# A change to a kernel

A Trainium2 kernel in raw Bass. Each change is traced through the code before it is run; then its result is given, and at the end why.

## The inputs

From the reference program:

~~~python
D_MODEL = 1024
BATCH = 1
SEQ = 512
DEPTH = 2
HEAD_DIM = 64
D_MIX = D_MODEL
D_FF = 2816
PLE_DIM = 256
ROPE_THETA = 10000.0
LN_EPS = 1e-5
RMS_EPS = 1e-6
NEG_INF = -1e30
LOG_FLOOR = 1e-30
ATTN_QBLK = 128
NSA_WIDTH = D_MIX // 4
NSA_HEADS = NSA_WIDTH // HEAD_DIM
NSA_KV = 1
CMP_LEN = 32
CMP_STRIDE = 16
CMP_HID = 256
SEL_BLOCK = 64
SEL_TOPN = 16
SEL_FORCE = 1e4
NSA_WINDOW = 512
NSA_QBLK = SEL_BLOCK
SWA_WIDTH = D_MIX // 4
SWA_HEADS = SWA_WIDTH // HEAD_DIM
SWA_KV = 2
SWA_WINDOW = 128
HGRN_WIDTH = D_MIX // 2
HGRN_HEADS = 4
HGRN_DIM = HGRN_WIDTH // HGRN_HEADS
HGRN_CHUNK = 64
N_IN = (NSA_WIDTH + 6 * NSA_KV * HEAD_DIM + 3 * NSA_HEADS
        + SWA_WIDTH + 2 * SWA_KV * HEAD_DIM + 4 * HGRN_WIDTH)
kernel_name = 'hybrid_nsa_swa_hgrn2_macaron_deepnorm'
_drawn_inputs = setup_inputs
def setup_inputs(seed: int = 0) -> dict:
    key = jax.random.key(seed)
    ks = jax.random.split(key, 20)
    f32 = jnp.float32
    beta = (8.0 * DEPTH) ** -0.25
    def nrm(k, shape, scale):
        return jax.random.normal(k, shape, f32) * scale
    return {
        'x': nrm(ks[0], (BATCH, SEQ, D_MODEL), 1.0),
        'p': nrm(ks[1], (DEPTH, BATCH, SEQ, PLE_DIM), 1.0),
        'ln_g': 1.0 + nrm(ks[2], (DEPTH, 3, D_MODEL), 0.02),
        'ln_b': nrm(ks[3], (DEPTH, 3, D_MODEL), 0.02),
        'ffn_w_gu': nrm(ks[4], (DEPTH, 2, D_MODEL, 2 * D_FF), D_MODEL ** -0.5),
        'ffn_w_down': nrm(ks[5], (DEPTH, 2, D_FF, D_MODEL), beta * D_FF ** -0.5),
        'w_in': nrm(ks[6], (DEPTH, D_MODEL, N_IN), D_MODEL ** -0.5),
        'w_out': nrm(ks[7], (DEPTH, D_MIX, D_MODEL), beta * D_MIX ** -0.5),
        'cmp_pos': nrm(ks[8], (DEPTH, CMP_LEN, HEAD_DIM), 0.1),
        'cmp_k_w1': nrm(ks[9], (DEPTH, CMP_LEN * HEAD_DIM, CMP_HID), (CMP_LEN * HEAD_DIM) ** -0.5),
        'cmp_k_w2': nrm(ks[10], (DEPTH, CMP_HID, HEAD_DIM), CMP_HID ** -0.5),
        'cmp_v_w1': nrm(ks[11], (DEPTH, CMP_LEN * HEAD_DIM, CMP_HID), (CMP_LEN * HEAD_DIM) ** -0.5),
        'cmp_v_w2': nrm(ks[12], (DEPTH, CMP_HID, HEAD_DIM), CMP_HID ** -0.5),
        'swa_sinks': nrm(ks[13], (DEPTH, SWA_HEADS), 0.5),
        'hgrn_lb_raw': nrm(ks[14], (DEPTH, HGRN_WIDTH), 0.1),
        'hgrn_norm_g': 1.0 + nrm(ks[15], (DEPTH, HGRN_WIDTH), 0.02),
        'ple_w': nrm(ks[16], (DEPTH, PLE_DIM, D_MODEL), beta * PLE_DIM ** -0.5),
        'ple_gate_w': nrm(ks[17], (DEPTH, D_MODEL, D_MODEL), D_MODEL ** -0.5),
        'ple_gate_b': nrm(ks[18], (DEPTH, D_MODEL), 0.02),
    }
def setup_inputs(seed=0):
    import zlib
    import numpy as np
    out = dict(_drawn_inputs(seed))
    spreads = {}
    factors = {'cmp_pos': 7.947,
     'cmp_k_w1': 4.628,
     'cmp_k_w2': 4.836,
     'swa_sinks': 8.0,
     'hgrn_lb_raw': 4.548,
     'hgrn_norm_g': 8.0,
     'ple_gate_b': 8.0}
    for name, (base, spread) in spreads.items():
        noise = np.random.default_rng([zlib.crc32(name.encode()), seed]).standard_normal(out[name].shape)
        drawn = base * np.exp(spread * noise) if base else spread * noise
        out[name] = __import__('jax').numpy.asarray(drawn.astype(out[name].dtype))
    for name, factor in factors.items():
        out[name] = (out[name] * factor).astype(out[name].dtype)
    return out
~~~

## The kernel

This version passes the check below. Parts that the changes do not touch are left out, as marked.

~~~python
from contextlib import ExitStack
import numpy as np
import concourse.bass as bass
from concourse import mybir
F32 = mybir.dt.float32
F32R = mybir.dt.float32r
ALU = mybir.AluOpType
ACT = mybir.ActivationFunctionType
AX = mybir.AxisListType
P = 128
D_MODEL, SEQ, DEPTH, D_FF, PLE_DIM = 1024, 512, 2, 2816, 256
HEAD_DIM, NSA_HEADS, SWA_HEADS, HGRN_HEADS = 64, 4, 4, 4
CMP_LEN, CMP_STRIDE, CMP_HID = 32, 16, 256
N_CMP = (SEQ - CMP_LEN) // CMP_STRIDE + 1
DT = D_MODEL // P
FT = D_FF // P
QT = SEQ // P
# ... lines 18 to 28 left out
T_Q, T_CMP, T_SLC, T_WIN, T_GATE, T_SQ, T_SK, T_SV, T_HQ, T_HF, T_HI, T_HG = 0, 2, 3, 4, 5, 6, 8, 9, 10, 14, 18, 22
C_ID, C_ROT, C_DUP, C_ROTDUP, C_BAND, C_CAUSAL, C_CMP = (P * k for k in range(7))
C_MASK = C_BAND
NC = 32
C_HG = C_CMP + QT * NC
# ... lines 34 to 46 left out
        for half in (0, 64):
# ... lines 48 to 59 left out
        same = (s // (2 * m)) == (t // (2 * m))
# ... lines 61 to 66 left out
def build(nc, x, p, ln_g, ln_b, ffn_w_gu, ffn_w_down, w_in, w_out, cmp_pos, cmp_k_w1, cmp_k_w2, cmp_v_w1,
          cmp_v_w2, swa_sinks, hgrn_lb_raw, hgrn_norm_g, ple_w, ple_gate_w, ple_gate_b, consts_d, rope_d, out):
    with ExitStack() as whole:
        def place(at, name, shape, dt=F32):
            tile = nc.alloc_sbuf_tensor_at(name, shape, dt, offset=at[0])
            at[0] += 4 * int(np.prod(shape[1:]))
            at[0] += -at[0] % 32
            assert at[0] <= SBUF_END
            return tile
        ps = whole.enter_context(nc.psum_tensor("banks", [P, 8, 512], F32))
        low = [SBUF_BEGIN]
        ident = place(low, "ident", [P, P])
        mean_w = place(low, "mean_w", [P, P])
        mask_r = place(low, "mask_r", [P, C_HG - C_MASK], F32R)
        ident_r = place(low, "ident_r", [P, P], F32R)
# ... lines 82 to 97 left out
        SIZE = {"y_raw": (2, 4, 2), "y_ok": DT, "m0_mm": 1, "squared": DT, "sq_used": DT - 1, "acc": DT - 2,
                "mean_mm": 1, "sq_mm": 1, "d2_out": 1, "v_out": 1, "r_out": 1, "scaled": DT, "affine": DT, "x_hi": DT, "x_lo": DT,
                "gate_done": FT, "h_done": FT, "h_hi": FT, "h_lo": FT,
                "p_in": 16 * QT, "p_turned": PT_, "p_hi": PT_, "p_lo": PT_, "e_act": DT, "e_done": DT,
                "misc_in": 16 * 4, "aux_in": 16 * 3, "rope_in": 16 * 2, "made": 4, "out_act": 13, "out_dve": 13,
                "a0": 4, "d0": 4, "a1": 4, "d1": 4, "d2": 4, "p2": 4, "a2": 4, "d3": 4, "c_mm": 16, "att_done": 16,
                "b4_mm": 17, "b4_out": 17, "st_mm": 12, "st_out": 12, "pv_done": 16, "o_raw": 4, "sq_done": 4, "ms_mm": 4,
                "ms_out": 4, "rs_act": 4, "o_done": 4, "pos_turned": 1, "pos_out": 1, "blk_zero": 1, "blk_done": 2,
# ... lines 106 to 114 stand in the diff
            sems[name] = nc.alloc_semaphore(name)
        raw_in = [nc.alloc_semaphore(f"raw_in{k}") for k in range(RAW)]
        def upto(name, i, n):
            size = SIZE[name]
            if isinstance(size, int):
                return sems[name], size * i + n
            return sems[name], (i // len(size)) * sum(size) + sum(size[:i % len(size)]) + n
        steps = {"dve": 0, "act": 0}
        def then(eng, which, ins):
            ins.then_inc(sems[f"{which}_step"], 1)
            steps[which] += 1
            eng.wait_ge(sems[f"{which}_step"], steps[which])
        def piece_of(w, layer, k0, kt, c0, n=P):
            return w[layer].rearrange("(t p) n -> p t n", p=P)[:, k0:k0 + kt, c0:c0 + n]
        stream, split_at, first_of, cmp_at = [], [], {}, {}
        def add(src, kt, n=P, split=True, cmp=None):
            if split:
                split_at.append(len(stream))
            stream.append((src, kt, n, len(split_at) - 1 if split else None, cmp))
        DOWN = ((0, 8), (8, 8), (16, 6))
        for layer in range(DEPTH):
# ... lines 136 to 172 left out
        def load_piece(sp, c):
            src, kt, n, _n, _cmp = stream[c]
            if c >= RAW:
# ... lines 176 to 178 left out
                else:
                    sp.wait_ge(sems["cmp_mm"], cmp + 1)
            sp.dma_start(raw_view(c), src).then_inc(raw_in[c % RAW], 16)
# ... lines 182 to 185 left out
        def split_hi(act, n):
# ... lines 187 to 192 left out
            act.activation(part_view(whi, n), raw_view(c).rearrange("p k n -> p (k n)"), ACT.Copy).then_inc(sems["hi_done"], 1)
# ... lines 194 to 205 left out
        def multiply(pe, n, bank, hi, lo, first=True, last=True, ks=None, ready=None, finish=True):
            kt = stream[split_at[n]][1]
            ks = range(kt) if ks is None else ks
            pe.wait_ge(sems["lo_done"], n + 1)
            slot = n % SPLIT
            for i, k in enumerate(ks):
                if ready:
                    ready(k)
                mm = three(pe, ps[:, bank, :], whi[:, slot, k, :], wlo[:, slot, k, :], hi(k), lo(k),
                           first and i == 0, last and i == len(ks) - 1)
            if finish:
                mm.then_inc(sems["mm_done"], 1)
        def multiply_first(pe, n, banks, version):
            for u in range(3):
                pe.wait_ge(sems["lo_done"], n + u + 1)
            for k in range(DT + 1):
# ... lines 222 to 227 left out
                if k:
                    pe.wait_ge(*upto("x_lo", version, k))
                    for u in range(3):
                        slot = (n + u) % SPLIT
                        mm = pe.matmul(ps[:, banks[u], :], whi[:, slot, k - 1, :], xlo[:, k - 1, :], start=False, stop=(k == DT))
                        if k == DT:
                            mm.then_inc(sems["mm_done"], 1)
# ... lines 235 to 243 left out
        def m0_pe(pe, i, tiles):
            for j in range(tiles):
                pe.wait_ge(*upto("y_raw", i, j + 1))
                mm = pe.matmul(ps[:, 6, :], mean_w[:], xT[:, j, :], start=(j == 0), stop=(j == tiles - 1))
            mm.then_inc(sems["m0_mm"], 1)
        def norm_act(act, i, version, between):
# ... lines 250 to 254 left out
            act.activation(shift[:], shift[:], ACT.Exp, scale=-0.5).then_inc(sems["r_out"], 1)
            for j in range(DT):
# ... lines 257 to 259 left out
                act.activation(xhi[:, j, :], xT[:, j, :], ACT.Identity, bias=b, scale=g).then_inc(sems["x_hi"], 1)
                act.activation(xT[:, j, :], xT[:, j, :], ACT.Identity, bias=b, scale=g).then_inc(sems["affine"], 1)
# ... lines 262 to 309 left out
        def ffn_pe(pe, layer, half):
# ... lines 311 to 317 left out
            for j in range(DT):
                for part, (k0, kt) in enumerate(DOWN):
# ... lines 320 to 329 left out
                    if (j, part) == (3, 0) and half:
                        pe.wait_ge(*upto("p_in", layer, 16 * QT))
                        for k in range(PT_):
                            for t in range(QT):
                                mm = pe.transpose(ps[:, 2 + k, t * P:(t + 1) * P], pin[:, t, k * P:(k + 1) * P], ident[:])
# ... lines 335 to 454 left out
        E_BANK, G_BANK = (0, 1, 2, 6, 7, 0, 4, 5), (3, 4, 5, 1, 2, 3, 6, 7)
        def embed_pe(pe, layer, at_, tiles):
# ... lines 457 to 461 left out
            for j in tiles:
# ... lines 463 to 465 left out
                for k in range(PT_):
                    mm = three(pe, ps[:, E_BANK[j], :], hi[:, k, m * P:(m + 1) * P], lo[:, k, m * P:(m + 1) * P],
                               phi[:, k, :], plo[:, k, :], k == 0, k == PT_ - 1)
            if tiles[-1] == whole_[-1]:
                mm.then_inc(sems["mm_done"], 1)
        def turn_out(pe, layer, tiles):
            for j in tiles:
                pe.wait_ge(*upto("e_done", layer, max(j + 1, 6)))
                if j >= 4:
                    pe.wait_ge(*upto("emptied", 1, j - 3))
                for t in range(QT):
                    mm = pe.transpose(ps[:, j % 4, t * P:(t + 1) * P], xT[:, j, t * P:(t + 1) * P], ident[:])
                mm.then_inc(sems["turned"], 1)
# ... lines 479 to 497 left out
        def ple_act(act, layer):
# ... lines 499 to 506 left out
            def x_high(j):
                act.wait_ge(sems["mm_done"], n0 + 11)
                act.wait_ge(*upto("e_done", layer, max(j + 1, 6)))
                act.activation(xhi[:, j, :], xT[:, j, :], ACT.Copy).then_inc(sems["x_hi"], 1)
# ... lines 511 to 565 left out
        at_m = [low[0]]
        proj = place(at_m, "proj", [P, 22, SEQ])
        lev = place(at_m, "lev", [P, 2 * LEVELS, SEQ])
        hmask = place(at_m, "hmask", [P, (LEVELS + 1) * P])
        rotm = place(at_m, "rotm", [P, 3 * P])
        reset = place(at_m, "reset", [P, SEQ])
        lsp = place(at_m, "lsp", [P, SEQ])
        lsg = place(at_m, "lsg", [P, SEQ])
        karg = place(at_m, "karg", [P, SEQ])
        logf = place(at_m, "logf", [P, SEQ])
        cum = place(at_m, "cum", [P, SEQ])
        qkd = place(at_m, "qkd", [P, 4, SEQ])
        v_tok = place(at_m, "v_tok", [P, 2, QT, P])
        att = place(at_m, "att", [P, 2, P])
        kd_t = place(at_m, "kd_t", [P, P])
        state = place(at_m, "state", [P, 2, P])
        dec = place(at_m, "dec", [P, 2, QT])
# ... lines 583 to 589 stand in the diff
        st_cmp = place(at_m, "st_cmp", [P, 3, UN])
        gates = place(at_m, "gates", [P, QT, 3 * NSA_HEADS])
        anyv = place(at_m, "anyv", [P, 1])
        mx = place(at_m, "mx", [P, 2, 2])
        nb = place(at_m, "nb", [P, 2, 2])
        sums = place(at_m, "sums", [P, 2, 2])
        rec = place(at_m, "rec", [P, 2, 2])
        e_sink = place(at_m, "e_sink", [P, 2, 2])
        assert at_m[0] <= STAGE_END
        var, rms, pos2 = xsum, shift, kd_t[0:CMP_LEN, :]
        cos, sin, sin_part = lsp, lsg, (karg, logf)
        prob = lev[:, 4:8, :].rearrange("p (a b) n -> p a b n", b=2)
        prob_t = lev[:, 8:14, :].rearrange("p (a b) n -> p a b n", b=2)
# ... lines 603 to 609 stand in the diff
                ("q", T_Q, 0, T_HQ), ("q", T_Q + 1, 0, T_HQ + 1), ("k", T_SLC, 0, T_HF), ("k", T_WIN, 0, T_HF + 1))
        QS_DONE = (1, 2, 2, 2, 3, 4, 4, 4)
        BLK = (T_HQ + 3, T_HF + 3)
# ... lines 613 to 619 left out
        def chunk_tile(s):
            return lev[:, ORDER[s] - T_HG, :] if ORDER[s] >= T_HG else proj[:, ORDER[s], :]
        def level(h, lv):
            return lev[:, LEVELS * (h % 2) + lv, :]
        def qd_of(h):
            return qkd[:, h % 2, :]
        def kd_of(h):
            return qkd[:, 2 + h % 2, :]
        def pairs(t, lv, side):
            return t.rearrange("p (b s m) -> p s b m", s=2, m=1 << lv)[:, side]
        def last_of(t, lv):
            m = 1 << lv
            v = t.rearrange("p (b s m) -> p s b m", s=2, m=m)[:, 0, :, m - 1:m]
            return v.broadcast_to([P, SEQ // (2 * m), m])
        def tokens(c):
            return slice(c * P, (c + 1) * P)
        def half(hh):
            return slice(64 * hh, 64 * hh + 64)
# ... lines 638 to 647 left out
        def in_pe(pe, layer):
            i, version, n0 = mix_of(layer)
            def values_turned(h):
# ... lines 651 to 653 left out
                for c in range(QT):
                    mm = pe.transpose(ps[:, 4, tokens(c)], proj[:, T_HI + h, tokens(c)], ident[:])
                mm.then_inc(sems["b4_mm"], 1)
            def products(n):
# ... lines 658 to 670 left out
                if c < QT - 1:
                    pe.wait_ge(*upto("b4_out", layer, b4_k(h, c)))
                    pe.transpose(ps[:, 4, 0:P], kd_of(h)[:, tok], ident[:]).then_inc(sems["b4_mm"], 1)
                elif h + 1 < H:
                    values_turned(h + 1)
                else:
                    pe.wait_ge(*upto("b4_out", layer, 4 * H))
                    for u, t in enumerate((T_SLC, T_WIN)):
                        projected(pe, layer, t)
                        for c in range(QT):
                            mm = pe.transpose(ps[:, 4, 256 * u + 64 * c:256 * u + 64 * c + 64], proj[64:128, t, tokens(c)],
                                              ident[64:128, 64:128])
                    mm.then_inc(sems["b4_mm"], 1)
            def outputs(n):
# ... lines 685 to 696 left out
                pe.matmul(ps[:, 6, tok], v_tok[:, h % 2, c, :], att[:, n % 2, :], start=(c == 0), stop=True).then_inc(sems["pv_done"], 1)
            def rotate(rs):
# ... lines 699 to 705 left out
                for m, first in ((2, 0), (1, 1)):
                    for r in rs:
                        kind, src, row, _dst = ROPE[r]
                        bank = 2 + 2 * (r % 2) + first
                        if kind == "k":
                            mm = pe.matmul(ps[:, bank, :], rotm[row:row + 64, m * P:(m + 1) * P], proj[row:row + 64, src, :], start=True, stop=True)
                        elif first == 0:
                            mm = pe.matmul(ps[:, bank, :], rotm[:, 0:P], proj[:, src, :], start=True, stop=True)
                        else:
                            continue
                        if first or kind == "q":
                            mm.then_inc(sems["rope_mm"], 1)
            multiply_first(pe, n0, (0, 1, 2), version)
            for s in range(3, N_IN):
# ... lines 720 to 722 left out
                if s == 4:
                    pe.wait_ge(*upto("misc_in", layer, 16 * 4))
                    pe.transpose(ps[:, 7, 0:CMP_LEN], pos2, ident[0:CMP_LEN, 0:CMP_LEN]).then_inc(sems["pos_turned"], 1)
# ... lines 726 to 739 left out
                if s >= FIRST_ROPE:
                    r = 2 * (s - FIRST_ROPE)
                    if r == 0:
                        pe.wait_ge(*upto("att_done", layer, STEPS))
# ... lines 744 to 746 left out
        def in_act(act, layer):
            i, version, n0 = mix_of(layer)
            def out(s):
# ... lines 750 to 752 left out
                act.activation(chunk_tile(s), ps[:, chunk_bank(s), :], ACT.Copy).then_inc(sems["out_act"], 1)
# ... lines 754 to 775 left out
            def values_out(h):
                act.wait_ge(*upto("b4_mm", layer, b4_v(h) + 1))
                if h >= 2:
                    act.wait_ge(*upto("pv_done", layer, QT * (h - 1)))
                act.activation(v_tok[:, h % 2].rearrange("p c d -> p (c d)"), ps[:, 4, :], ACT.Copy).then_inc(sems["b4_out"], 1)
            out(0)
            out(2)
            for s in range(3, N_IN + 1):
# ... lines 784 to 802 left out
                for g in range(H):
                    if n == squares_step(g):
# ... lines 805 to 807 left out
                        act.activation(rms[:], proj[:, T_HI + g, :], ACT.Square).then_inc(sems["sq_done"], 1)
                    if n == squares_step(g) + 1:
                        act.wait_ge(*upto("ms_out", layer, g + 1))
                        then(act, "act", act.activation(rms[:], var[:], ACT.Ln))
                        act.activation(rms[:], rms[:], ACT.Exp, scale=-0.5).then_inc(sems["rs_act"], 1)
            act.preload_act_table_set("exp_and_others")
        def in_dve(dve, layer):
# ... lines 815 to 820 left out
            def part(h, k):
# ... lines 822 to 841 left out
                if k == 2:
                    dve.wait_ge(*upto("d1", layer, h + 1))
                    if h >= 2:
                        dve.wait_ge(*upto("pv_done", layer, QT * (h - 1)))
# ... lines 846 to 850 left out
                if k == 3:
# ... lines 852 to 856 left out
                    dve.tensor_tensor(qd_of(h), qd_of(h), proj[:, T_HQ + h, :], ALU.mult).then_inc(sems["d3"], 1)
            def keep_state(n):
                h, c = n // QT, n % QT
                dve.wait_ge(*upto("st_mm", layer, 3 * h + c + 1))
                if n:
                    dve.wait_ge(*upto("pv_done", layer, n))
# ... lines 863 to 868 left out
            def choose(n):
                dve.wait_ge(*upto("c_mm", layer, n + 1))
                if n >= 2:
                    dve.wait_ge(*upto("pv_done", layer, n - 1))
                for lv in range(LEVELS, -1, -1):
                    chosen = hmask[:, tokens(lv)].bitcast(mybir.dt.int32)
                    one, all_ = ps[:, 2 + lv // 4, tokens(lv % 4)], att[:, n % 2, :]
                    if lv < LEVELS:
                        chosen, one, all_ = (pairs(v, lv, 1) for v in (chosen, one, all_))
# ... lines 878 to 881 left out
            def rotate(r):
                kind, src, row, dst = ROPE[r]
# ... lines 884 to 896 left out
            def cut_blocks(kv):
# ... lines 898 to 902 left out
                for s_ in range(2):
                    for up in range(2):
                        src = full[:, 16 * up:16 * up + 16 * N_CMP].rearrange("p (n l s) -> p s l n", l=8, s=2)[:, s_]
# ... lines 906 to 910 left out
            for s in range(3, N_IN + 1):
# ... lines 912 to 926 left out
                for g in range(H):
                    if n == QT * g + QT:
                        dve.wait_ge(*upto("pv_done", layer, n))
                        dve.tensor_copy(proj[:, T_HI + g, :], ps[:, 6, :]).then_inc(sems["o_raw"], 1)
# ... lines 931 to 949 left out
        def in_pool(pool, layer):
# ... lines 951 to 956 left out
            for h in range(H):
                pool.wait_ge(*upto("d1", layer, h + 1))
                if h >= 2:
                    pool.wait_ge(*upto("pv_done", layer, QT * (h - 1)))
# ... lines 961 to 963 left out
            pool.wait_ge(*upto("c_mm", layer, STEPS))
            for kv in range(2):
                d = pool.memset(blocks_of(kv)[:, :, N_CMP:32], 0.0)
            d.then_inc(sems["blk_zero"], 1)
            pool.wait_ge(*upto("rope_in", layer, 32))
            for r in range(8):
                kind, src, row, dst = ROPE[r]
                if kind == "q":
                    pool.wait_ge(*upto("rope_mm", layer, r + 1))
                    pool.tensor_tensor(proj[:, dst, :], proj[:, src, :], cos[:], ALU.mult).then_inc(sems["rope_cos"], 1)
        def mix_sp(sp, state, layer):
            i, version, n0 = mix_of(layer)
            load_until(sp, state, split_at[n0 + 5] + 1)
            sp.wait_ge(*upto("sq_mm", 3 * layer, 1))
            sp.dma_start(hmask[:], consts_d[:, C_HG:C_END]).then_inc(sems["misc_in"], 16)
            for hh in range(2):
                sp.dma_start(pos2[:, half(hh)], cmp_pos[layer]).then_inc(sems["misc_in"], 16)
            sp.dma_start(rotm[:], consts_d[:, C_ROT:C_ROT + 3 * P]).then_inc(sems["misc_in"], 16)
            load_until(sp, state, split_at[n0 + 12])
            for hh in range(2):
                sp.dma_start(w2k[:, :, half(hh)], cmp_k_w2[layer].rearrange("(t p) n -> p t n", p=P)).then_inc(sems["aux_in"], 16)
            sp.dma_start(w2v[:], cmp_v_w2[layer].rearrange("(t p) n -> p t n", p=P)).then_inc(sems["aux_in"], 16)
# ... lines 986 to 991 left out
        SWA, SLC, WIN = range(3)
        SWA_N, GROUPS = 2 * QT, 4
        units = [(SWA, g, i, max(i - 1, 0)) for g in range(2) for i in range(QT)]
        units += [(kind, g, i, 0) for g in range(2) for i in range(QT) for kind in (SLC, WIN)]
        UNITS = len(units)
        ENDS = (QT - 1, 2 * QT - 1, 4 * QT - 1, 6 * QT - 1)
        GROUP_TILE = (2, 3, 0, 1)
# ... lines 999 to 1013 stand in the diff
            return ps[:, 4, :].rearrange("p (h n) -> p h n", h=2)[:, :, 0:width(n)]
        def value_of(kind, g, c):
            if kind == SWA:
                return v_tok[:, 1, c, 64 * g:64 * g + 64]
            u = kind - SLC
            return v_tok[:, 0, 2 * u + c // 2, 64 * (c % 2):64 * (c % 2) + 64]
        def heads_pe(pe, layer):
            i_norm, version, n0 = mix_of(layer)
            w0 = n0 + N_IN
            def scores(n):
# ... lines 1024 to 1038 stand in the diff
                    evicted(n - 1)
                if n == SWA_N:
                    pe.wait_ge(*upto("hid_dve", layer, 1))
                for hh in range(2):
                    b, c0 = (4, 2 * P * hh) if units[n][0] == SWA else (4 + hh, 0)
                    for c in range(width(n) // P):
                        mm = pe.transpose(ps[:, b, c0 + c * P:c0 + (c + 1) * P], prob[:, n % 2, hh, tokens(c)], ident[:])
                mm.then_inc(sems["pt_ready"], 1)
            def values(n):
                kind, g, i, k0 = units[n]
                evicted(n)
                if n == 0:
                    pe.wait_ge(*upto("sv_out", layer, 1))
                elif n - 1 in ENDS:
                    pe.wait_ge(*upto("o_lo", layer, ENDS.index(n - 1) + 1))
                blocks = width(n) // P
                for c in range(blocks):
                    for hh in range(2):
                        mm = pe.matmul(ps[half(hh), 6, tokens(i)], value_of(kind, g, k0 + c), prob_t[:, n % 3, hh, tokens(c)],
# ... lines 1058 to 1068 stand in the diff
                    c = CMP_TURNS.index(n)
                    if c == 0:
                        pe.wait_ge(*upto("blk_done", layer, 2))
                    at_k, at_v = cmp_at[layer, 0, c], cmp_at[layer, 1, c]
                    for one in (at_k, at_v):
                        pe.wait_ge(raw_in[one % RAW], 16 * (one // RAW + 1))
                    for k in range(4):
                        for kv, one in enumerate((at_k, at_v)):
                            mm = pe.matmul(ps[32 * kv:32 * kv + 32, 5, 0:CMP_HID], blocks_of(kv)[:, 4 * c + k, :], w_cmp(one)[:, k, :],
                                           start=(c == 0 and k == 0), stop=(c == 3 and k == 3))
                    mm.then_inc(sems["cmp_mm"], 1)
                if n == HID_TURN:
                    pe.wait_ge(*upto("half_done", layer, 3))
                    pe.wait_ge(*upto("hid_dve", layer, 1))
                    for m in range(2):
                        mm = pe.transpose(ps[:, 7, 64 * m:64 * m + 64], hid_t[:, m * P:(m + 1) * P], ident[0:64, 0:64])
                    mm.then_inc(sems["hid_turned"], 1)
                if n == KC_TURN:
                    pe.wait_ge(*upto("aux_in", layer, 16 * 3))
                    pe.wait_ge(*upto("hid_out", layer, 1))
# ... lines 1089 to 1095 stand in the diff
                    masks = c_mat(C_CMP, QT * NC).rearrange("p (i z n) -> p i z n", z=1, n=NC).broadcast_to([P, QT, 2, NC])
                    for g in range(2):
                        pe.matmul(ps[:, 7, g * 2 * QT * NC:(g + 1) * 2 * QT * NC], ident_r[:], masks, start=True, stop=False)
                        for i in range(QT):
# ... lines 1100 to 1117 stand in the diff
                if c == 0:
                    pe.wait_ge(*upto("gates_in", layer, 1))
# ... lines 1120 to 1127 stand in the diff
            def att_piece(a, ks, bank, first=True, last=True):
                multiply(pe, w0 + DT + a, bank, lambda k: xhi[:, k, :], lambda k: xlo[:, k, :], first=first, last=last, ks=ks, finish=last)
            def squared(j):
# ... lines 1131 to 1134 left out
            for t, bank, sem, wide in ((T_SV, 6, "sv_turned", P), (T_GATE, 7, "gate_turned", 32)):
                projected(pe, layer, t)
                for c in range(QT):
                    mm = pe.transpose(ps[:, bank, wide * c:wide * (c + 1)], proj[0:wide, t, tokens(c)], ident[0:wide, 0:wide])
                mm.then_inc(sems[sem], 1)
            pe.wait_ge(*upto("out_act", layer, 13))
            pe.wait_ge(*upto("out_dve", layer, 13))
            pe.wait_ge(*upto("rope_out", layer, 4))
# ... lines 1143 to 1157 stand in the diff
                    pe.wait_ge(*upto("o_lo", layer, GROUPS - 1))
                    att_piece(a, (2, 3, 0), a, last=False)
            pe.wait_ge(*upto("o_lo", layer, GROUPS))
# ... lines 1161 to 1181 left out
        def heads_act(act, layer):
            i_norm, version, n0 = mix_of(layer)
            w0 = n0 + N_IN
            def out_hi(g):
                act.wait_ge(*upto("v_done", layer, ENDS[g] + 1))
                act.activation(xhi[:, GROUP_TILE[g], :], ps[:, 6, :], ACT.Copy).then_inc(sems["o_hi"], 1)
            def between(n):
                if n == 0:
                    act.wait_ge(*upto("gate_turned", layer, 1))
                    src = ps[:, 7, 0:P].rearrange("p (c d) -> p c d", d=32)[:, :, 0:3 * NSA_HEADS]
                    act.activation(gates[:], src, ACT.Tanh, scale=0.5).then_inc(sems["gates_in"], 1)
                    act.wait_ge(*upto("sv_turned", layer, 1))
                    act.activation(v_tok[:, 1].rearrange("p c d -> p (c d)"), ps[:, 6, :], ACT.Copy).then_inc(sems["sv_out"], 1)
                    act.wait_ge(*upto("rope_out", layer, 8))
                    act.wait_ge(sems["mm_done"], w0)
                if n < H:
                    if n >= 2:
                        act.wait_ge(*upto("hg_gated", layer, n - 1))
                    act.activation((lsp, lsg)[n % 2][:], lev[:, n, :], ACT.Tanh, scale=0.5).then_inc(sems["hg_act"], 1)
                if 1 <= n <= H:
                    act.wait_ge(*upto("hg_gated", layer, n))
                    act.activation(xhi[:, 3 + n, :], proj[:, T_HI + n - 1, :], ACT.Copy).then_inc(sems["hg_hi"], 1)
                if n == HID_ACT:
                    act.wait_ge(*upto("cmp_mm", layer, 4))
# ... lines 1206 to 1226 stand in the diff
                if n < UNITS:
                    kind, w_ = units[n][0], width(n)
                    act.wait_ge(*upto("nb_ready", layer, n + 1))
                    if n >= 2:
                        act.wait_ge(*upto("pt_ready", layer, n - 1))
                    if kind == SWA:
                        act.activation(e_sink[:, n % 2, :], e_sink[:, n % 2, :], ACT.Exp)
                    for hh in range(2):
# ... lines 1235 to 1249 stand in the diff
            act.preload_act_table_set("natural_log_exp_and_others")
            for a in range(4, DT):
                split_hi(act, w0 + DT + a)
# ... lines 1253 to 1260 left out
        def heads_dve(dve, layer):
            i_norm, version, n0 = mix_of(layer)
            w0 = n0 + N_IN
            def between(n):
                if n - 1 in CHUNK_TURNS:
                    c = CHUNK_TURNS.index(n - 1)
                    dve.wait_ge(sems["mm_done"], w0 + c + 1)
                    dve.scalar_tensor_tensor(out=xT[:, c, :], in0=xT[:, c, :], scalar=ALPHA, in1=ps[:, 7, :],
                                             op0=ALU.mult, op1=ALU.add).then_inc(sems["half_done"], 1)
                if n == 0:
                    dve.wait_ge(*upto("gates_in", layer, 1))
                    then(dve, "dve", dve.tensor_scalar(gates[:], gates[:], 0.5, 0.5, ALU.mult, ALU.add))
                    then(dve, "dve", dve.tensor_scalar(anyv[:], c_mat(C_CMP, 1), -1.0, None, ALU.is_ge))
                    g0 = gates[:, 0, :].rearrange("p (h b) -> p b h", b=3)[:, 0]
                    then(dve, "dve", dve.tensor_scalar(g0, g0, anyv[:, 0:1], None, ALU.mult))
                if n < H:
                    dve.wait_ge(*upto("hg_act", layer, n + 1))
                    z, o = lev[:, n, :], proj[:, T_HI + n, :]
                    then(dve, "dve", dve.scalar_tensor_tensor(out=z, in0=(lsp, lsg)[n % 2][:], scalar=1.0, in1=z, op0=ALU.add, op1=ALU.mult))
                    dve.tensor_tensor(o, o, z, ALU.mult).then_inc(sems["hg_gated"], 1)
                if 1 <= n <= H:
                    dve.wait_ge(*upto("hg_hi", layer, n))
                    dve.tensor_tensor(xlo[:, 3 + n, :], proj[:, T_HI + n - 1, :], xhi[:, 3 + n, :], ALU.subtract).then_inc(sems["hg_lo"], 1)
                if n == HID_DVE:
                    dve.wait_ge(*upto("hid_act", layer, 1))
                    dve.scalar_tensor_tensor(out=hid_t, in0=hid_t, scalar=1.0, in1=ps[0:64, 5, 0:CMP_HID],
                                             op0=ALU.add, op1=ALU.mult).then_inc(sems["hid_dve"], 1)
                if n == SC_TURN:
                    dve.wait_ge(*upto("sc_ready", layer, 1))
                    sc = ps[:, 7, :].rearrange("p (u n) -> p u n", n=NC)
                    then(dve, "dve", dve.tensor_reduce(st_cmp[:, 0, :], sc, AX.X, ALU.max))
                    dve.tensor_tensor(p_cmp, sc, st_cmp[:, 0, :, None].broadcast_to([P, UN, NC]), ALU.subtract).then_inc(sems["sc_sub"], 1)
                if n == SC_TURN + 1:
                    dve.wait_ge(*upto("sc_exp", layer, 1))
                    then(dve, "dve", dve.tensor_reduce(st_cmp[:, 1, :], p_cmp[:, :, 0:N_CMP], AX.X, ALU.add))
                    then(dve, "dve", dve.reciprocal(st_cmp[:, 2, :], st_cmp[:, 1, :]))
                    for g in range(2):
                        gc = gates[:, :, :].rearrange("p i (h b) -> p b i h", b=3)[:, 0, :, 2 * g:2 * g + 2]
# ... lines 1299 to 1308 stand in the diff
                kind, g, i, k0 = units[n]
                w_ = width(n)
# ... lines 1311 to 1320 stand in the diff
                    then(dve, "dve", dve.scalar_tensor_tensor(out=m2, in0=m2, scalar=SCALE, in1=two_sinks, op0=ALU.mult, op1=ALU.max))
                    dve.tensor_tensor(es, two_sinks, m2, ALU.subtract)
                    dve.tensor_scalar(nb2, m2, -1.0, None, ALU.mult).then_inc(sems["nb_ready"], 1)
                else:
                    dve.tensor_scalar(nb2, m2, -SCALE, None, ALU.mult).then_inc(sems["nb_ready"], 1)
            def normalise(n):
                kind, g, i, k0 = units[n]
                w_, s2, r2 = width(n), sums[:, n % 2, :], rec[:, n % 2, :]
                dve.wait_ge(*upto("exp_done", layer, n + 1))
                if kind == SWA:
                    then(dve, "dve", dve.tensor_tensor(s2, s2, e_sink[:, n % 2, :], ALU.add))
                then(dve, "dve", dve.reciprocal(r2, s2))
                if kind != SWA:
                    gk = gates[:, i, :].rearrange("p (h b) -> p b h", b=3)[:, kind, 2 * g:2 * g + 2]
                    then(dve, "dve", dve.tensor_tensor(r2, r2, gk, ALU.mult))
                for hh in range(2):
                    d = dve.tensor_scalar(prob[:, n % 2, hh, 0:w_], prob[:, n % 2, hh, 0:w_], rec[:, n % 2, hh:hh + 1], None, ALU.mult)
                d.then_inc(sems["p_norm"], 1)
            def out_lo(g):
                dve.wait_ge(*upto("o_hi", layer, g + 1))
                j = GROUP_TILE[g]
                dve.tensor_tensor(xlo[:, j, :], ps[:, 6, :], xhi[:, j, :], ALU.subtract).then_inc(sems["o_lo"], 1)
            for n in range(UNITS + 3):
                if n < UNITS:
# ... lines 1345 to 1359 stand in the diff
            def add(a, bank, sem):
                dve.wait_ge(sems["mm_done"], w0 + DT + a + 1)
                dve.tensor_tensor(xT[:, a, :], xT[:, a, :], ps[:, bank, :], ALU.add).then_inc(sems[sem], 1)
# ... lines 1363 to 1395 left out
        masks = place(at_s, "masks", [P, C_HG - C_MASK])
        xo = xin
        def start_sp(sp, state):
            sp.dma_start(ident[:], consts_d[:, C_ID:C_ID + P]).then_inc(sems["ident_in"], 16)
# ... lines 1400 to 1404 left out
            for src, r0, n in ((ln_g.rearrange("l t (j q) -> (l t j) q", q=P), PG, 24 * DEPTH),
# ... lines 1406 to 1409 left out
                sp.dma_start(rows[r0:r0 + n, :], src).then_inc(sems["rows_in"], 16)
            sp.dma_start(masks[:], consts_d[:, C_MASK:C_HG]).then_inc(sems["masks_in"], 16)
# ... lines 1412 to 1415 left out
        def start_pe(pe):
            pe.wait_ge(sems["ident_in"], 16)
            for j in range(DT):
                if j % 4 == 0:
                    pe.wait_ge(sems[f"x_in{j // 4}"], 16 * QT)
                if j >= 5:
                    pe.wait_ge(*upto("emptied", 0, j - 4))
                for t in range(QT):
                    mm = pe.transpose(ps[:, 3 + j % 5, tokens(t)], xin[:, t, tokens(j)], ident[:])
                mm.then_inc(sems["turned"], 1)
            pe.wait_ge(*upto("emptied", 0, 4))
            pe.wait_ge(sems["rows_in"], 16 * 5)
            pe.transpose(ps[:, 6, 0:P], rows[:], ident[:]).then_inc(sems["par_in"], 1)
        def start_act(act):
            act.preload_act_table_set("natural_log_exp_and_others")
            for j in range(DT):
                act.wait_ge(*upto("emptied", 0, j + 1))
                act.activation(xhi[:, j, :], xT[:, j, :], ACT.Copy).then_inc(sems["x_hi"], 1)
# ... lines 1434 to 1444 left out
        def start_dve(dve):
            for j in range(DT + 1):
                if j < DT:
                    dve.wait_ge(*upto("turned", 0, j + 1))
                    dve.tensor_copy(xT[:, j, :], ps[:, 3 + j % 5, :]).then_inc(sems["emptied"], 1)
# ... lines 1450 to 1477 left out
        def out_tile(act, j):
            act.wait_ge(*upto("turned", 1, j + 1))
            act.activation(xo[:, :, tokens(j)], ps[:, j % 4, :].rearrange("p (t n) -> p t n", n=P), ACT.Copy).then_inc(sems["emptied"], 1)
        def end_sp(sp):
            for f in range(2):
                sp.wait_ge(*upto("emptied", 1, 4 * f + 4))
# ... lines 1484 to 1548 left out
~~~

## The check

Each version is built for the chip and then run in the instruction-level simulator with its race detector on. The run must end, and the outputs must be finite and agree with the reference within bounds. A version can fail by a data race, a semaphore race, a deadlock, NaN or inf, wrong values, a read of memory that it has not written, or a refusal by the build. The simulator fills memory that was never written with NaN and refuses most reads of bytes that still belong to an earlier tile. The race detector takes semaphore waits and drains, with what follows from them, as order. Queue order serves between TensorE's matmuls and transposes, except in the row-tile case below; on another engine it does not order a compute instruction's write after an earlier compute instruction's read, whatever the distance. It also counts as data races, when nothing orders them, two engines on one PSUM bank and 32-partition quadrant, reads included; two matmuls from different row tiles of one tiling mode into one bank and quadrant; and two Pool instructions in which different Q7 cores both read or both write the same 16 partitions, the cores being counted from each operand's start partition. A wait on an engine's compute instruction covers its earlier compute instructions. Most reads of SBUF or PSUM bytes last written under another tensor's name are refused, padding included.

## Change 1, to the kernel above

~~~diff
--- before.py
+++ after.py
@@ -106,9 +106,9 @@
                 "rope_mm": 8, "rope_cos": 4, "rope_step": 8, "rope_out": 8,
                 "sv_turned": 1, "sv_out": 1, "gate_turned": 1, "gates_in": 1, "hg_act": 4, "hg_gated": 4, "hg_hi": 4, "hg_lo": 4,
                 "cmp_mm": 4, "hid_act": 1, "hid_dve": 1, "hid_turned": 1, "hid_out": 1, "kc_mm": 1, "kc_out": 3,
-                "sc_ready": 1, "sc_sub": 1, "sc_exp": 1, "pc_done": 1, "pct_ready": 4, "pct_act": 2, "pct_dve": 2,
+                "sc_ready": 1, "sc_sub": 1, "sc_exp": 1, "pc_done": 1, "pct_ready": 1, "pct_out": 1,
                 "half_done": DT, "s_ready": 24, "nb_ready": 24, "exp_done": 24, "p_norm": 24, "pt_ready": 24,
-                "ev_act": 20, "ev_dve": 20, "v_done": 24, "o_hi": 4, "o_lo": 4, "turned": DT, "emptied": DT}
+                "ev_act": 24, "v_done": 24, "o_hi": 4, "o_lo": 4, "turned": DT, "emptied": DT}
         sems = {name: nc.alloc_semaphore(name) for name in SIZE}
         for name in ("hi_done", "lo_done", "mm_done", "dve_step", "act_step", "ident_in", "x_in0", "x_in1", "rows_in", "masks_in", "sinks_in",
                      "par_in", "lbt", "lba", "fixed", "stored"):
@@ -583,7 +583,8 @@
         pos_t = place(at_m, "pos_t", [P, CMP_LEN])
         w2k = place(at_m, "w2k", [P, 2, P])
         w2v = place(at_m, "w2v", [P, 2, HEAD_DIM])
-        hid = place(at_m, "hid", [P, 2, 64])
+        hid = place(at_m, "hid", [P, 2, 32])
+        hid_v = place(at_m, "hid_v", [P, 2, 4, 32])
         kc = place(at_m, "kc", [P, 2, NC])
         vc = place(at_m, "vc", [P, HEAD_DIM])
         UN = NSA_HEADS * QT
@@ -603,7 +604,7 @@
         sq_m = [lev[:, 0, :], lev[:, 1, :]]
         hid_t = karg[0:64, 0:CMP_HID]
         p_cmp = cum[:, :].rearrange("p (u n) -> p u n", n=NC)
-        pt_cmp = qkd[0:N_CMP, :, :].rearrange("p a (b n) -> p (a b) n", n=P)
+        pt_cmp = qkd[:, 0, :]
         H, STEPS, FIRST_STEP, N_IN = HGRN_HEADS, HGRN_HEADS * QT, 7, 26
         FIRST_ROPE = FIRST_STEP + STEPS
         ROPE = (("q", T_SQ, 0, T_SQ), ("q", T_SQ + 1, 0, T_SQ + 1), ("k", T_SK, 0, T_HQ + 2), ("k", T_SK, 64, T_HF + 2),
@@ -999,15 +1000,11 @@
         KH = DT // 2
         CMP_TURNS = (0, 2, 3, 5)
         HID_ACT, HID_DVE, HID_TURN, KC_TURN, SC_TURN, PCT_TURN = 6, 7, 8, 9, 10, 12
-        CHUNK_TURNS = (5, 6, 7, 11, 16, 17, 18, 19)
-        SPLIT_TURNS = (4, 5, 6, 8, 13, 15, 16, 17, 19, 20, 21, 22)
+        CHUNK_TURNS = (5, 6, 7, 11, 14, 15, 16, 17)
+        SPLIT_TURNS = (4, 5, 6, 8, 13, 14, 15, 16, 18, 19, 20, 21)
         def width(n):
             kind, g, i, k0 = units[n]
             return (i + 1 - k0) * P
-        ev_a, ev_d = [], []
-        for n in range(UNITS):
-            ev_a.append((ev_a[-1] if n else 0) + (n >= SWA_N or n % 2 == 0))
-            ev_d.append((ev_d[-1] if n else 0) + (n >= SWA_N or n % 2 == 1))
         def c_mat(c, n=P):
             return mask_r[:, c - C_MASK:c - C_MASK + n]
         def turned_both(n):
@@ -1024,15 +1021,17 @@
                 kind, g, i, k0 = units[n]
                 if n >= 2:
                     pe.wait_ge(*upto("exp_done", layer, n - 1))
+                w_ = width(n)
+                wm = w_ if kind == SWA else P
                 for hh in range(2):
                     qs = proj[half(hh), (T_SQ if kind == SWA else T_HQ) + g, tokens(i)]
                     ks = ((T_HQ + 2, T_HF + 2)[g], T_HF, T_HF + 1)[kind]
-                    mm = pe.matmul(ps[:, 2 * (n % 2) + hh, 0:width(n)], qs, proj[half(hh), ks, k0 * P:(i + 1) * P], start=True, stop=True)
+                    pe.matmul(ps[:, 2 * (n % 2) + hh, 0:w_], qs, proj[half(hh), ks, k0 * P:(i + 1) * P], start=True, stop=False)
+                for hh in range(2):
+                    mm = pe.matmul(ps[:, 2 * (n % 2) + hh, w_ - wm:w_], ident_r[:], c_mat(C_CAUSAL + P - wm, wm), start=False, stop=True)
                 mm.then_inc(sems["s_ready"], 1)
             def evicted(n):
-                pe.wait_ge(*upto("ev_act", layer, ev_a[n]))
-                if ev_d[n]:
-                    pe.wait_ge(*upto("ev_dve", layer, ev_d[n]))
+                pe.wait_ge(*upto("ev_act", layer, n + 1))
             def turn(n):
                 pe.wait_ge(*upto("p_norm", layer, n + 1))
                 if n:
@@ -1058,11 +1057,12 @@
                                        start=(c == 0 and (kind == SWA or (kind == SLC and i == 0))),
                                        stop=(kind == SWA and c == blocks - 1))
                 if n in ENDS[2:]:
-                    pe.wait_ge(*upto("pct_act", layer, g + 1))
-                    pe.wait_ge(*upto("pct_dve", layer, g + 1))
-                    for hh in range(2):
-                        turned = pt_cmp[:, (2 * g + hh) * QT:(2 * g + hh + 1) * QT, :].rearrange("p a n -> p (a n)")
-                        mm = pe.matmul(ps[half(hh), 6, :], vc[0:N_CMP, :], turned, start=False, stop=True)
+                    pe.wait_ge(*upto("pct_out", layer, 1))
+                    for i4 in range(QT):
+                        for hh in range(2):
+                            q4 = slice(32 * ((2 * i4 + hh) % 4), 32 * ((2 * i4 + hh) % 4) + 32)
+                            mm = pe.matmul(ps[half(hh), 6, tokens(i4)], vc[q4, :], pt_cmp[q4, tokens(2 * g + i4 // 2)], start=False,
+                                           stop=(i4 == QT - 1))
                 mm.then_inc(sems["v_done"], 1)
             def compressed(n):
                 if n in CMP_TURNS:
@@ -1089,7 +1089,8 @@
                     for m in range(2):
                         pe.matmul(ps[:, 7, 0:N_CMP], w2k[:, m, :], hid[:, m, 0:N_CMP], start=(m == 0), stop=(m == 1))
                     for m in range(2):
-                        mm = pe.matmul(ps[0:N_CMP, 7, P:P + HEAD_DIM], hid[:, m, 32:32 + N_CMP], w2v[:, m, :], start=(m == 0), stop=(m == 1))
+                        mm = pe.matmul(ps[:, 7, P:P + HEAD_DIM], hid_v[:, m, :, :].rearrange("p a n -> p (a n)"), w2v[:, m, :],
+                                       start=(m == 0), stop=(m == 1))
                     mm.then_inc(sems["kc_mm"], 1)
                 if n == SC_TURN:
                     pe.wait_ge(*upto("kc_out", layer, 3))
@@ -1100,18 +1101,11 @@
                             o = ps[:, 7, (g * QT + i) * 2 * NC:(g * QT + i + 1) * 2 * NC]
                             mm = pe.matmul(o, proj[:, T_Q + g, tokens(i)], kc[:, :, :].rearrange("p s n -> p (s n)"), start=False, stop=(i == QT - 1))
                     mm.then_inc(sems["sc_ready"], 1)
-                if PCT_TURN <= n < PCT_TURN + 4:
-                    h = n - PCT_TURN
-                    if h == 0:
-                        pe.wait_ge(*upto("pc_done", layer, 1))
-                        pe.wait_ge(*upto("half_done", layer, 4))
-                    elif h % 2:
-                        pe.wait_ge(*upto("pct_act", layer, h // 2 + 1))
-                    else:
-                        pe.wait_ge(*upto("pct_dve", layer, h // 2))
-                    for i in range(QT):
-                        p4 = p_cmp[:, (h // 2 * QT + i) * 2 + h % 2, 0:N_CMP]
-                        mm = pe.transpose(ps[0:N_CMP, 7, tokens(i)], p4, ident[:])
+                if n == PCT_TURN:
+                    pe.wait_ge(*upto("pc_done", layer, 1))
+                    pe.wait_ge(*upto("half_done", layer, 4))
+                    for u4 in range(4):
+                        mm = pe.transpose(ps[:, 7, tokens(u4)], p_cmp[:, 4 * u4:4 * u4 + 4, :].rearrange("p u n -> p (u n)"), ident[:])
                     mm.then_inc(sems["pct_ready"], 1)
             def chunk(n):
                 c = CHUNK_TURNS.index(n)
@@ -1120,8 +1114,8 @@
                     pe.wait_ge(*upto("hg_lo", layer, 4))
                 elif n == SC_TURN + 1:
                     pe.wait_ge(*upto("sc_sub", layer, 1))
-                elif n == PCT_TURN + 4:
-                    pe.wait_ge(*upto("pct_dve", layer, 2))
+                elif n == PCT_TURN + 2:
+                    pe.wait_ge(*upto("pct_out", layer, 1))
                 else:
                     pe.wait_ge(*upto("half_done", layer, c))
                 multiply(pe, w0 + c, 7, lambda k: xhi[:, KH + k, :], lambda k: xlo[:, KH + k, :])
@@ -1143,15 +1137,15 @@
             scores(0)
             pe.wait_ge(*upto("rope_out", layer, 8))
             for n in range(UNITS + 3):
+                if n >= 3:
+                    values(n - 3)
                 if n + 1 < UNITS:
                     scores(n + 1)
-                if n >= 3:
-                    values(n - 3)
-                if 1 <= n <= UNITS:
-                    turn(n - 1)
                 compressed(n)
                 if n in CHUNK_TURNS:
                     chunk(n)
+                if 1 <= n <= UNITS:
+                    turn(n - 1)
                 if n >= UNITS:
                     a = n - UNITS
                     pe.wait_ge(*upto("exp_done", layer, UNITS if a == 2 else UNITS - 1))
@@ -1206,21 +1200,21 @@
                     act.activation(hid_t, ps[0:64, 5, 0:CMP_HID], ACT.Tanh, scale=0.5).then_inc(sems["hid_act"], 1)
                 if n == HID_TURN:
                     act.wait_ge(*upto("hid_turned", layer, 1))
-                    act.activation(hid[:, :, :].rearrange("p a n -> p (a n)"), ps[:, 7, 0:P], ACT.Copy).then_inc(sems["hid_out"], 1)
+                    turned = ps[:, 7, 0:P].rearrange("p (m b n) -> p m b n", m=2, b=2)
+                    act.activation(hid[:], turned[:, :, 0, :], ACT.Copy)
+                    act.activation(hid_v[:], turned[:, :, 1:2, :].broadcast_to([P, 2, 4, 32]), ACT.Copy).then_inc(sems["hid_out"], 1)
                 if n == KC_TURN:
                     act.wait_ge(*upto("kc_mm", layer, 1))
                     act.wait_ge(*upto("made", layer, 4))
                     for s_ in range(2):
                         act.activation(kc[half(s_), s_, 0:N_CMP], ps[half(s_), 7, 0:N_CMP], ACT.Copy, scale=0.5).then_inc(sems["kc_out"], 1)
-                    act.activation(vc[0:N_CMP, :], ps[0:N_CMP, 7, P:P + HEAD_DIM], ACT.Copy, scale=0.5).then_inc(sems["kc_out"], 1)
+                    act.activation(vc[:], ps[:, 7, P:P + HEAD_DIM], ACT.Copy, scale=0.5).then_inc(sems["kc_out"], 1)
                 if n == SC_TURN + 1:
                     act.wait_ge(*upto("sc_sub", layer, 1))
                     act.activation(p_cmp, p_cmp, ACT.Exp, scale=SCALE).then_inc(sems["sc_exp"], 1)
-                if n in (PCT_TURN, PCT_TURN + 2):
-                    h = n - PCT_TURN
-                    act.wait_ge(*upto("pct_ready", layer, h + 1))
-                    act.activation(pt_cmp[:, QT * h:QT * (h + 1), :].rearrange("p a n -> p (a n)"), ps[0:N_CMP, 7, :],
-                                   ACT.Copy).then_inc(sems["pct_act"], 1)
+                if n == PCT_TURN + 1:
+                    act.wait_ge(*upto("pct_ready", layer, 1))
+                    act.activation(pt_cmp, ps[:, 7, :], ACT.Copy).then_inc(sems["pct_out"], 1)
                 if n in SPLIT_TURNS:
                     split_hi(act, w0 + SPLIT_TURNS.index(n))
             for n in range(UNITS + 3):
@@ -1235,15 +1229,13 @@
                         e = act.activation(prob[:, n % 2, hh, 0:w_], ps[:, 2 * (n % 2) + hh, 0:w_], ACT.Exp, scale=SCALE,
                                            bias=nb[:, n % 2, hh:hh + 1], accum_out=sums[:, n % 2, hh:hh + 1])
                     e.then_inc(sems["exp_done"], 1)
-                if 2 <= n < UNITS + 2 and (n - 2 >= SWA_N or n % 2 == 0):
+                if 2 <= n < UNITS + 2:
                     m = n - 2
                     act.wait_ge(*upto("pt_ready", layer, m + 1))
                     if m >= 3:
                         act.wait_ge(*upto("v_done", layer, m - 2))
-                    if units[m][0] == SWA:
-                        act.activation(prob_t[:, m % 3, :, 0:width(m)], turned_both(m), ACT.Copy).then_inc(sems["ev_act"], 1)
-                    else:
-                        act.activation(prob_t[:, m % 3, 0, 0:width(m)], ps[:, 4, 0:width(m)], ACT.Copy).then_inc(sems["ev_act"], 1)
+                    src = turned_both(m) if units[m][0] == SWA else ps[:, 4:6, 0:width(m)]
+                    act.activation(prob_t[:, m % 3, :, 0:width(m)], src, ACT.Copy).then_inc(sems["ev_act"], 1)
                 if n - 3 in ENDS:
                     out_hi(ENDS.index(n - 3))
                 between(n)
@@ -1299,10 +1291,6 @@
                         rc = st_cmp[:, 2, 2 * QT * g:2 * QT * (g + 1)].rearrange("p (i s) -> p i s", s=2)
                         then(dve, "dve", dve.tensor_tensor(rc, rc, gc, ALU.mult))
                     dve.tensor_tensor(p_cmp, p_cmp, st_cmp[:, 2, :, None].broadcast_to([P, UN, NC]), ALU.mult).then_inc(sems["pc_done"], 1)
-                if n in (PCT_TURN + 1, PCT_TURN + 3):
-                    h = n - PCT_TURN
-                    dve.wait_ge(*upto("pct_ready", layer, h + 1))
-                    dve.tensor_copy(pt_cmp[:, QT * h:QT * (h + 1), :].rearrange("p a n -> p (a n)"), ps[0:N_CMP, 7, :]).then_inc(sems["pct_dve"], 1)
                 if n in SPLIT_TURNS:
                     split_lo(dve, w0 + SPLIT_TURNS.index(n))
             def row_max(n):
@@ -1311,10 +1299,6 @@
                 m2, nb2, es = mx[:, n % 2, :], nb[:, n % 2, :], e_sink[:, n % 2, :]
                 all_ = ps[:, 2 * (n % 2):2 * (n % 2) + 2, 0:w_]
                 dve.wait_ge(*upto("s_ready", layer, n + 1))
-                wm = w_ if kind == SWA else P
-                masks = c_mat(C_CAUSAL + P - wm, wm)
-                tail = all_[:, :, w_ - wm:w_]
-                then(dve, "dve", dve.tensor_tensor(tail, tail, masks[:, None, :].broadcast_to([P, 2, wm]), ALU.add))
                 then(dve, "dve", dve.tensor_reduce(m2, all_, AX.X, ALU.max))
                 if kind == SWA:
                     two_sinks = sinks[:, SWA_HEADS * layer + 2 * g:SWA_HEADS * layer + 2 * g + 2]
@@ -1345,15 +1329,6 @@
                     row_max(n)
                 if 1 <= n <= UNITS:
                     normalise(n - 1)
-                if 2 <= n < UNITS + 2 and (n - 2 >= SWA_N or n % 2 == 1):
-                    m = n - 2
-                    dve.wait_ge(*upto("pt_ready", layer, m + 1))
-                    if m >= 3:
-                        dve.wait_ge(*upto("v_done", layer, m - 2))
-                    if units[m][0] == SWA:
-                        dve.tensor_copy(prob_t[:, m % 3, :, 0:width(m)], turned_both(m)).then_inc(sems["ev_dve"], 1)
-                    else:
-                        dve.tensor_copy(prob_t[:, m % 3, 1, 0:width(m)], ps[:, 5, 0:width(m)]).then_inc(sems["ev_dve"], 1)
                 if n - 3 in ENDS:
                     out_lo(ENDS.index(n - 3))
                 between(n)
~~~

### Trace

1. Hunks in order.
- SIZE: `pct_ready` 1, new `pct_out` 1, `pct_act`/`pct_dve`/`ev_dve` removed, `ev_act` 24.
- `hid` becomes [P,2,32]; new `hid_v` [P,2,4,32].
- `pt_cmp` becomes `qkd[:, 0, :]`, all 128 partitions.
- `CHUNK_TURNS`, `SPLIT_TURNS` shift; `ev_a`/`ev_d` go.
- `scores`: masks added by matmul into banks 0 to 3; `evicted` waits only `ev_act`.
- `values` at ENDS[2:]: eight K=32 matmuls into bank 6.
- `compressed`: V matmul with `hid_v`, 128 output rows in bank 7; one PCT turn with four transposes.
- `chunk`: waits `pct_out` at 14.
- PE loop: values, scores, compressed, chunk, turn.
- ACT: two copies for `hid`/`hid_v`, full `vc`, one `pt_cmp` copy, all evictions.
- DVE: pct copies, mask add and evictions removed.

2. Counters. Does `ev_act` reach what `evicted(n)` awaits? ACT evicts for `2 <= n < UNITS + 2`, so 24 increments per layer against SIZE 24, and `evicted(n)` waits n+1. `pct_ready` and `pct_out` each rise once per layer (PE n=12, ACT n=13). The counts agree.

3. Space. `hid` shrinks from 512 to 256 bytes per partition and `hid_v` adds 2*4*32*4 = 1024; growth is 768 bytes. The total cannot be formed because base constants are left out; the `assert at_m[0] <= STAGE_END` covers it.

4. Masks in `scores`. For SWA unit 1, w_=256 and wm=256, so `w_ - wm:w_` is 0:256 and the mask columns begin at C_CAUSAL-128 = C_BAND; for unit 0 wm=128 and the causal part is used. For SLC i=3, w_=512, wm=128, columns 384:512. The start=True matmul wrote 0:w_, so the bits are set there and start=False adds. Row tiles: the hh=0 and hh=1 products contract 64 rows at partitions 0 and 64, but go to banks 2*(n%2) and 2*(n%2)+1; the mask matmul contracts 128 rows, another tiling mode. `s_ready` comes from the last one, and the DVE now only reads. This addition closes.

5. Could the new PE order deadlock? At PE n, `values(n-3)` needs `ev_act` n-2, from ACT iteration n-1: that needs exp(n-1), hence scores(n-1) from PE n-2, and turn(n-3) from PE n-2. For chunks before `turn`: at n=5 `hg_lo` 4 comes from DVE between(4), which needs scores(4) from PE n=3 and exp(3). At n=7, `half_done` 2 comes from DVE between(7), after row_max(7) (scores(7), PE n=6) and normalise(6). At n=12, `half_done` 4 needs chunk 11 and DVE between(12), whose scores(12) went out at PE n=11. At n=14, `pct_out` needs ACT between(13): exp(13) from scores(13) at PE n=12, eviction m=11 from turn(11) at PE n=12. At n=15, `half_done` 5 needs scores(15) from PE n=14 and exp(14), which needs only `pt_ready` 13 from PE n=13. Nothing waits on a later PE iteration.

6. Do the wider reads touch unwritten bytes? `blocks_of(kv)[:, :, N_CMP:32]` is zeroed by the Pool, so `hid_t` has 64 finite rows, and the transposes write `ps[:, 7, 0:128]`. `hid` takes the b=0 half and `hid_v` four copies of the b=1 half; `hid_out` sits on the later ACT copy, and a wait on an engine's compute instruction covers its earlier compute instructions. `vc[:]` is written on 128 rows before `kc_out` 3. `p_cmp` is written over all 32 columns by the subtract, Exp and multiply. Its column 31 carries whatever the C_CMP mask gives there, and `vc` row 31 comes from zero blocks, which adds zero. No NaN source appears.

7. Index check of `pt_cmp`. Unit u = (g*4+i)*2+hh. Transpose u4 takes units 4*u4 to 4*u4+3, so unit u lands at partition 32*(u%4), column block u//4 = 2g+i//2. The read uses `(2 * i4 + hh) % 4` and `tokens(2 * g + i4 // 2)`: the same. Values are right, and each 32-row copy of `vc` matches its slice.

8. Which row tiles do these matmuls use? The lines are `ps[half(hh), 6, tokens(i4)]`, `vc[q4, :]`, `pt_cmp[q4, ...]`. By hand for g=0:
- i4=0 hh=0: rows 0:32, output partitions 0:64, bank 6 columns 0:128.
- i4=0 hh=1: rows 32:64, output 64:128.
- i4=1 hh=0: rows 64:96, output 0:64, columns 128:256.
- i4=1 hh=1: rows 96:128, output 64:128.
- i4=2 and 3 repeat rows 0, 32, 64, 96 on columns 256:512.

All have K=32 and 64 output columns: one tiling mode. For hh=0 the row tile alternates 0, 64, 0, 64, while the output remains in bank 6, quadrants 0 and 1. For hh=1 it alternates 32, 96 in quadrants 2 and 3.

9. Does anything order i4=0 against i4=1? The only wait before the loop is `pe.wait_ge(*upto("pct_out", layer, 1))`; within it no semaphore is raised or awaited, and only the last matmul carries `v_done`. Different columns do not help: the Trainium skill's PSUM page states that different row tiles may not access one bank at the same time, and that two TensorE writes from different row tiles of one mode into one bank and quadrant raise the collision. The check takes queue order between TensorE's matmuls and transposes except across row tiles of one mode in one bank and quadrant. The removed code contracted `vc[0:N_CMP, :]`, 31 rows always at partition 0, so all its writes shared one row tile. The suspicion therefore stands: an unordered pair, on every run at n-3 = 15.

10. Other bank accesses. Eviction in ACT reads `ps[:, 4:6, 0:width(m)]` after `pt_ready`, and the next `turn` waits `evicted(n - 1)`. Bank 7 is passed from the pct transposes to the ACT copy by `pct_ready` and to chunk 14 by `pct_out`. Four transposes into `ps[:, 7, tokens(u4)]` use K=128, one row tile. Both close.

11. Weighing. Order, counts, indices and initialisation hold in the printed lines. The bank 6 writes from row tiles 0 and 64 (and 32 and 96) have nothing between them and occur on every schedule of layer 0. The forecast is a data race reported on PSUM bank 6 when the compressed values are accumulated.

Verdict before the run: it fails with a data race (chance of passing: 6 in 100).

### Result

The version failed with a data race.

~~~text
PsumBankConflict: PSUM bank conflict (core 0): PE WRITE(banks) and the earlier PE WRITE(banks) both use PSUM bank 6, partitions 0-31, and nothing orders them: the earlier instruction is PE instruction #2839 and engine PE is only synchronized with PE instructions through #2804. PSUM collision: two Tensor Engine matmuls from different row tiles (stationary operands at SBUF partitions 0 and 64, tiling mode 32x64) write the same PSUM bank quadrant (partitions 0-63 and 0-63) without ordering. The PE array runs different row tiles of one tiling mode concurrently; on trn2 this is NRT error 1004 (PSUM_COLLISION) at 4 or more fp32 columns per matmul and silently wrong sums at 1-2 columns.
Prior Instruction I-4530 :  PE Matmult wait:S[pct_out]>=1 out=[dt.float32@banks_set+3072:[[4096, 64], [1, 128]]] in=[dt.float32@qkd_83_set:[[2048, 32], [1, 128]], dt.float32@vc_95_set:[[64, 32], [1, 64]]] start_tensor_calc=False stop_tensor_calc=False tile_size=(32, 64) tile_position=(0, 0) 
Current Instruction I-4532 :  PE Matmult out=[dt.float32@banks_set+3200:[[4096, 64], [1, 128]]] in=[dt.float32@qkd_83_set+131072:[[2048, 32], [1, 128]], dt.float32@vc_95_set+4096:[[64, 32], [1, 64]]] start_tensor_calc=False stop_tensor_calc=False tile_size=(32, 64) tile_position=(64, 0) 
~~~

## Trying a fix

Steps 8 and 9 found this fault: the tiles at positions (0, 0) and (64, 0), both in mode 32x64, write bank 6, partitions 0-63, unordered, for `i4` 0 and 1. A repair must put a completion wait between the row tiles. Grouping `i4` by row tile needs only one.

~~~diff
--- before.py
+++ after.py
@@ -107,5 +107,5 @@
                 "sv_turned": 1, "sv_out": 1, "gate_turned": 1, "gates_in": 1, "hg_act": 4, "hg_gated": 4, "hg_hi": 4, "hg_lo": 4,
                 "cmp_mm": 4, "hid_act": 1, "hid_dve": 1, "hid_turned": 1, "hid_out": 1, "kc_mm": 1, "kc_out": 3,
-                "sc_ready": 1, "sc_sub": 1, "sc_exp": 1, "pc_done": 1, "pct_ready": 1, "pct_out": 1,
+                "sc_ready": 1, "sc_sub": 1, "sc_exp": 1, "pc_done": 1, "pct_ready": 1, "pct_out": 1, "cv_mm": 2,
                 "half_done": DT, "s_ready": 24, "nb_ready": 24, "exp_done": 24, "p_norm": 24, "pt_ready": 24,
                 "ev_act": 24, "v_done": 24, "o_hi": 4, "o_lo": 4, "turned": DT, "emptied": DT}
@@ -1059,9 +1059,13 @@
                 if n in ENDS[2:]:
                     pe.wait_ge(*upto("pct_out", layer, 1))
-                    for i4 in range(QT):
+                    for i4 in (0, 2, 1, 3):
+                        if i4 == 1:
+                            pe.wait_ge(*upto("cv_mm", layer, g + 1))
                         for hh in range(2):
                             q4 = slice(32 * ((2 * i4 + hh) % 4), 32 * ((2 * i4 + hh) % 4) + 32)
                             mm = pe.matmul(ps[half(hh), 6, tokens(i4)], vc[q4, :], pt_cmp[q4, tokens(2 * g + i4 // 2)], start=False,
                                            stop=(i4 == QT - 1))
+                        if i4 == 2:
+                            mm.then_inc(sems["cv_mm"], 1)
                 mm.then_inc(sems["v_done"], 1)
             def compressed(n):
~~~

Row tiles 0 and 32 finish `i4` 0 and 2 before 64 and 96 start; within each half, `hh` separates quadrants. `cv_mm` rises twice per layer, matching its size, and every wait follows its increment, so no deadlock arises. The order of `i4` leaves the sums unchanged, and SBUF does not grow. The semaphore total stays below that of the version before the change. The remaining risk is a fault hidden behind this one, in the later turns or layer 1. Chance of passing: 87 in 100.

The patched version passed the check.

The pass confirms that one completion wait per compressed-value turn cures the fault, and that the new order of `i4` deadlocks nothing; the chip was not tried. Row tiles 0 and 64 can no longer overlap in bank 6, and neither can 32 and 96. The rule requires this while each of these pairs writes the same quadrants. "A repair must put a completion wait" is false: contracting all 128 rows against zero-padded copies of `vc` would need none. No other printed place needs mending.

## Why change 1 failed

The deciding rule stands in the message and on the Trainium skill's PSUM page: different row tiles of one mode are not ordered by the queue and may not write one bank and quadrant together. Before the change, `vc[0:N_CMP, :]` always started at partition 0, so a single row tile protected these lines.

A chip would be harmed (not run): at 128 fp32 columns per matmul, both sources give error 1004.

The trace in hindsight. Steps 8 and 9 decided it, and the run confirmed their finding. Step 9 is inexact in "The only wait before the loop": `evicted(n)` at the top of `values` also waits before it. That wait orders the loop's matmuls no more against each other than `pct_out` does, so the finding stands.

Step 5 is false in "needs only `pt_ready` 13": exp(14) also waits `nb_ready` 15, which comes from row_max(14). That does not change its ending, since scores(14) goes out at PE n=13.

Step 6 rests on left-out lines for column 31: the C_CMP mask values, what `kc` holds in that column, and how the blocks get their position term. The patched version keeps the mask matmuls, the loop order over `n`, the `p_cmp` transposes and the slices of `vc` and `pt_cmp`, so its pass settles the doubts of steps 4, 5 and 7 for the simulator.

To carry over. When a matmul's operands become partition slices starting at 0, 32, 64 or 96, list row tile, bank and output quadrant for each trip of the loop: two different row tiles of one mode on one bank and quadrant need a wait or an explicit drain between them, whatever the columns.
